# A change to a kernel

A Trainium2 kernel in Tile for eight cores. Each change is traced through the code before it is run; then its result is given, and at the end why.

## The inputs

From the reference program:

~~~python
D_MODEL = 4096
BATCH = 1
SEQ = 256
DEPTH = 1
PLE_DIM = 256
HEAD_DIM = 128
D_MIX = D_MODEL
D_GDN = D_MIX // 2
D_ATT = D_MIX - D_GDN
GDN_V_HEADS = D_GDN // HEAD_DIM
GDN_K_HEADS = GDN_V_HEADS // 2
GDN_KEY_DIM = GDN_K_HEADS * HEAD_DIM
CONV_WIDTH = 5
CONV_DIM = 2 * GDN_KEY_DIM + D_GDN
GDN_CHUNK = 64
ATT_HEADS = D_ATT // HEAD_DIM
DILATED_PATTERNS = ((128, 1), (512, 4), (2048, 16))
ROPE_THETA = 10000.0
LN_EPS = 1e-5
RMS_EPS = 1e-6
NEG_INF = -1e30
SPLITS = (GDN_KEY_DIM, GDN_KEY_DIM, D_GDN, D_GDN, 2 * GDN_V_HEADS, 2 * GDN_V_HEADS,
          D_ATT, D_ATT, D_ATT, D_ATT)
N_IN = sum(SPLITS)
SPLIT_POINTS = tuple(int(c) for c in np.cumsum(SPLITS)[:-1])
kernel_name = 'hybrid_gdn_dilated_attention_encoder_layer'
_first_inputs = setup_float32
_narrow_inputs = setup_float32
~~~

The reference program's inputs, by name, type and shape, before any split over the cores:

~~~text
x: bfloat16 [1, 256, 4096]
p: bfloat16 [1, 1, 256, 256]
w_in: bfloat16 [1, 4096, 14400]
conv_w: bfloat16 [1, 5, 4096]
a_log: bfloat16 [1, 2, 16]
dt_bias: bfloat16 [1, 2, 16]
gdn_norm_w: bfloat16 [1, 128]
w_out: bfloat16 [1, 4096, 4096]
ln1_g: bfloat16 [1, 4096]
ln1_b: bfloat16 [1, 4096]
w_ple_gate: bfloat16 [1, 4096, 4096]
w_ple_up: bfloat16 [1, 256, 4096]
ln2_g: bfloat16 [1, 4096]
ln2_b: bfloat16 [1, 4096]
~~~

## The kernel

This version passes the check below.

~~~python
import numpy as np
import ml_dtypes
import concourse.bass as bass
import concourse.tile as tile
from concourse import mybir
F32 = mybir.dt.float32
BF = mybir.dt.bfloat16
ACT = mybir.ActivationFunctionType
OP = mybir.AluOpType
AX = mybir.AxisListType
NC = 8
S = 256
D = 4096
KT = 32
ALPHA = 2.0 ** 0.25
LN_EPS = 1e-5
O_Q, O_K, O_V, O_Z, O_A = 0, 1024, 2048, 4096, 6144
O_QB, O_KB, O_VB, O_ZB = 6208, 8256, 10304, 12352
def input_shard_spec():
    w8 = ("core_a", "core_b", "hbm")
    return {
        "a_log": (None, None, w8),
        "dt_bias": (None, None, w8),
        "w_out": (None, None, w8),
        "w_ple_gate": (None, None, w8),
        "w_ple_up": (None, None, w8),
    }
def _consts():
    bf = ml_dtypes.bfloat16
    j = np.arange(128)[:, None]
    i = np.arange(128)[None, :]
    ident = (j == i)
    rot = np.zeros((128, 128))
    for d in range(64):
        rot[d + 64, d] = -1.0
        rot[d, d + 64] = 1.0
    up = (j <= i)
    lo = (j >= i)
    ones = np.ones((128, 128))
    bd32 = (j // 32 == i // 32)
    bd64 = (j // 64 == i // 64)
    parts = [ident, rot, up, ones, lo, ones]
    for d in range(2):
        st = (j < i) if d == 0 else (j > i)
        parts += [st & bd32, -1.0 * (st & bd64 & ~bd32), -1.0 * (st & ~bd64)]
    cb = np.concatenate([np.asarray(p, np.float32) for p in parts], axis=1).astype(bf)
    pos = np.arange(256, dtype=np.float32)
    inv = (1.0 / (np.float32(10000.0) ** (np.arange(64, dtype=np.float32) / 64))).astype(np.float32)
    ang = (pos[None, :] * inv[:, None]).astype(np.float32)
    cos = np.concatenate([np.cos(ang)] * 2, axis=0)
    sin = np.concatenate([np.sin(ang)] * 2, axis=0)
    sc = np.float32(128 ** -0.5)
    qi = np.arange(256)[:, None]
    kj = np.arange(256)[None, :]
    cnt = (np.abs(qi - kj) <= 64).astype(np.float32) + (qi % 4 == kj % 4) + (qi % 16 == kj % 16)
    msk = np.where(cnt > 0, np.log(np.maximum(cnt, 1)), -1e30).astype(np.float32)
    msk = msk.reshape(2, 128, 256).transpose(1, 0, 2).reshape(128, 512)
    cf = np.concatenate([cos * sc, sin * sc, cos, sin, msk], axis=1).astype(np.float32)
    sel = np.zeros((16, 256), np.float32)
    for r in range(8):
        sel[r * 2, 0:128] = 1.0 / D
        sel[r * 2 + 1, 128:256] = 1.0 / D
    return cb, cf, sel, ident.astype(np.float32).astype(bf)
def kernel(tc: tile.TileContext, ins: dict, outs: list) -> None:
    nc = tc.nc
    out = outs[0]
    cb_np, cf_np, sel_np, id_np = _consts()
    cb_d = nc.inline_tensor(cb_np, name="cbf")
    cf_d = nc.inline_tensor(cf_np, name="cfp")
    sel_d = nc.inline_tensor(sel_np, name="csel")
    id_d = nc.inline_tensor(id_np, name="cid")
    x, p, w_in, conv_w = ins["x"], ins["p"], ins["w_in"], ins["conv_w"]
    groups = [list(range(NC))]
    pid = nc.sync.partition_id()
    pidv = nc.vector.partition_id()
    from contextlib import ExitStack
    with ExitStack() as es:
        cp = es.enter_context(tc.sbuf_pool(name="const", bufs=1))
        wp = es.enter_context(tc.sbuf_pool(name="w", bufs=9))
        sp = es.enter_context(tc.sbuf_pool(name="work", bufs=1))
        pa = es.enter_context(tc.psum_pool(name="pa", bufs=2))
        pb = es.enter_context(tc.psum_pool(name="pb", bufs=4))
        pc = es.enter_context(tc.psum_pool(name="pc", bufs=2))
        def psa(shape, dt=F32):
            return pa.tile(shape, dt, name="acc", tag="acc")
        def psb(shape, dt=F32):
            return pb.tile(shape, dt, name="tmp", tag="tmp")
        def psc(shape, dt=F32):
            return pc.tile(shape, dt, name="att", tag="att")
        share = {"yall": ("xtok", 1), "gall": ("xtok", 1), "ofin": ("xT", 1), "tt": ("E", 1), "ah": ("Pm", 1), "t2": ("upo", 1),
                 "abw": ("E", 1), "abx": ("A1", 1), "xo": ("A0", 1), "tb": ("A1", 1), "tq": ("A2", 1), "cols0": ("P21", 2), "cols1": ("P21", 2), "rows0": ("P20", 2), "rows1": ("P20", 2), "wrm": ("wrm", 1), "t2b": ("ex", 2),
                 "t2t": ("pT", 1), "fin": ("zbs", 1),
                 "rstd": ("Pt0", 2), "nmr": ("Pt0", 2), "s1r2": ("Pt1", 2), "s1ga": ("Pt1", 2),
                 "mu": ("P20", 2), "var": ("P20", 2), "s2r2": ("P21", 2), "s2ga": ("P21", 2),
                 "rs": ("oT2", 1), "pTt": ("vT", 1),
                 "k2": ("k2", 1)}
        def st(shape, dt, name):
            tag, bufs = share.get(name, (name, 1))
            return sp.tile(shape, dt, name=name, tag=tag, bufs=bufs)
        ident_t = cp.tile([128, 128], BF, name="ident")
        nc.scalar.dma_start(out=ident_t[:], in_=id_d[:, :])
        ident = ident_t[:]
        one1 = cp.tile([128, 1], BF, name="one1")
        nc.vector.memset(one1[:], 1.0)
        wrm = cp.tile([128, 512], BF, name="wrm")
        nc.vector.memset(wrm[:], 0.0)
        def warm(t, n):
            for _ in range(n):
                last = nc.tensor.matmul(t[:], wrm[:, 0:128], wrm[:], start=True, stop=True)
            return last
        warm(psc([128, 512]), 7)
        xtok = st([128, 2, D], BF, "xtok")
        xv = x[0].rearrange("(b t) d -> t b d", t=128)
        def wchunk():
            return wp.tile([128, 4128], BF, name="wt", tag="wt")
        class W:
            def __init__(self, offs, width, parts=2):
                self.t = []
                for hf in range(2):
                    t = wchunk()[:, 0:4096].rearrange("p (k c) -> p k c", c=256)
                    self.t.append(t)
                self.offs, self.width, self.kk = offs, width, KT // parts
                self.parts = parts
            def load(self, i, only=None):
                k0 = i * self.kk
                t = self.t[k0 // 16]
                for n, o in enumerate(self.offs):
                    if only is not None and n != only:
                        continue
                    nc.sync.dma_start(
                        out=t[:, k0 % 16:k0 % 16 + self.kk, n * self.width:(n + 1) * self.width],
                        in_=w_in[0, k0 * 128:(k0 + self.kk) * 128, bass.ds(o, self.width)].rearrange("(k p) c -> p k c", p=128))
            def all(self):
                for i in range(self.parts):
                    self.load(i)
                return self
            def __call__(self, k, sl):
                return self.t[k // 16][:, k % 16, sl]
        w_v = W([pid * 256 + O_V], 256, parts=4)
        w_qk = W([pid * 128 + O_K, pid * 128 + O_Q], 128)
        for qd in range(4):
            nc.sync.dma_start(out=xtok[:, :, qd * 1024:(qd + 1) * 1024], in_=xv[:, :, qd * 1024:(qd + 1) * 1024])
            w_v.load(qd)
            if qd == 0:
                abw = st([128, 4, 64 + S], BF, "abw")
                wab, xs = abw[:, :, 0:64], abw[:, :, 64:64 + S]
                xo = st([128, 2, 512], BF, "xo")
                nc.sync.dma_start(out=xo[:], in_=xv[:, :, bass.ds(pid * 512, 512)])
                nc.sync.dma_start(out=wab, in_=w_in[0, bass.ds(pid * 512, 512), O_A:O_A + 64].rearrange("(k p) c -> p k c", p=128))
        cwr = st([5, 512], BF, "cwr")
        nc.sync.dma_start(out=cwr[:, 0:128], in_=conv_w[0, :, bass.ds(pid * 128, 128)])
        nc.sync.dma_start(out=cwr[:, 128:256], in_=conv_w[0, :, bass.ds(pid * 128 + 1024, 128)])
        nc.sync.dma_start(out=cwr[:, 256:512], in_=conv_w[0, :, bass.ds(pid * 256 + 2048, 256)])
        w_qk.load(0, only=0)
        w_qk.load(1, only=0)
        w_z = W([pid * 256 + O_Z], 256, parts=4).all()
        w_qk.load(0, only=1)
        cb = cp.tile([128, cb_np.shape[1]], BF, name="cb")
        nc.sync.dma_start(out=cb[:], in_=cb_d[:, :])
        w_qk.load(1, only=1)
        blk = lambda n, m=1: cb[:, n * 128:(n + m) * 128]
        rotm, up, upones, lo, ones = blk(1), blk(2), blk(2, 2), blk(4), blk(3)
        oneslo = blk(3, 2)
        mk = [[blk(6 + d * 3 + n) for n in range(3)] for d in range(2)]
        adt = st([128, 2, 4], BF, "adt")
        nc.gpsimd.dma_start(out=adt[:, 0, :], in_=ins["a_log"][0].rearrange("a b -> (a b)").partition_broadcast(128))
        nc.gpsimd.dma_start(out=adt[:, 1, :], in_=ins["dt_bias"][0].rearrange("a b -> (a b)").partition_broadcast(128))
        nwr = st([1, 128], BF, "nwr")
        nc.gpsimd.dma_start(out=nwr[:], in_=ins["gdn_norm_w"][:, :])
        lnr = st([64, 128], BF, "lnr")
        nc.gpsimd.dma_start(out=lnr[0:32, :], in_=ins["ln1_g"][0, :].rearrange("(k p) -> k p", p=128))
        nc.gpsimd.dma_start(out=lnr[32:64, :], in_=ins["ln1_b"][0, :].rearrange("(k p) -> k p", p=128))
        w_qb = W([pid * 256 + O_QB], 256).all()
        cf = cp.tile([128, cf_np.shape[1]], F32, name="cf")
        nc.sync.dma_start(out=cf[:], in_=cf_d[:, :])
        cosq, sinq, cosk, sink = [cf[:, n * 256:(n + 1) * 256] for n in range(4)]
        amask = cf[:, 1024:1536]
        xT = st([128, KT, S], BF, "xT")
        acc_v = [psa([128, S]) for _ in range(2)]
        for qd in range(4):
            for g in range(qd * 2, qd * 2 + 2):
                t = psb([128, 4, S], BF)
                for kk in range(4):
                    for b in range(2):
                        nc.tensor.transpose(t[:, kk, b * 128:(b + 1) * 128], xtok[:, b, (g * 4 + kk) * 128:(g * 4 + kk + 1) * 128], ident)
                if g % 2 == 0:
                    nc.vector.tensor_copy(xT[:, g * 4:(g + 1) * 4, :], t[:])
                else:
                    nc.scalar.copy(xT[:, g * 4:(g + 1) * 4, :], t[:])
            if qd == 1:
                t = psb([128, 4, S], BF)
                for kk in range(4):
                    for b in range(2):
                        nc.tensor.transpose(t[:, kk, b * 128:(b + 1) * 128], xo[:, b, kk * 128:(kk + 1) * 128], ident)
                nc.vector.tensor_copy(xs, t[:])
                abp = psb([128, 2, 64])
                for b in range(2):
                    for k in range(4):
                        nc.tensor.matmul(abp[:, b, :], xs[:, k, b * 128:(b + 1) * 128], wab[:, k, :], start=(k == 0), stop=(k == 3))
                abx = st([128, 2, NC, 16], F32, "abx")
                for b in range(2):
                    nc.vector.tensor_copy(abx[:, 0, :, b * 8:(b + 1) * 8].rearrange("p r (c h) -> p r c h", h=2), abp[:, b, :].rearrange("p (c r h) -> p r c h", r=NC, h=2))
                with tc.collective(replica_groups=groups, shared_outs=[abx[:, 1]], sems=1) as cc:
                    (recv,) = cc.sems
                    inc = cc.remote_dma_broadcast_einops(abx[:, 1], abx[:, 0], remote_sem=recv, rearrange="R p S f -> S p R f")
                    cc.wait_inc(recv, inc, acquire=[abx[:, 1]])
            for c in range(2):
                for k in range(qd * 8, qd * 8 + 8):
                    nc.tensor.matmul(acc_v[c][:], w_v(k, slice(c * 128, (c + 1) * 128)), xT[:, k, :], start=(k == 0), stop=(k == KT - 1))
        cwT = st([128, 4, 5], F32, "cwT")
        t = psb([128, 4, 8], BF)
        for n in range(4):
            nc.tensor.transpose(t[:, n, 0:5], cwr[:, n * 128:(n + 1) * 128], ident[0:5, 0:5])
        nc.vector.tensor_copy(cwT[:], t[:, :, 0:5])
        def proj_fm(wt, c):
            a = psa([128, S])
            for k in range(KT):
                nc.tensor.matmul(a[:], wt(k, slice(c * 128, (c + 1) * 128)), xT[:, k, :], start=(k == 0), stop=(k == KT - 1))
            return a
        ea = st([128, 4], F32, "ea")
        nc.scalar.activation(ea[:], adt[:, 0, :], ACT.Exp)
        qT = st([128, S], BF, "qT")
        kT_ = st([128, S], BF, "kT")
        vT = st([128, 2, S], BF, "vT")
        dsts = [qT[:], kT_[:], vT[:, 0, :], vT[:, 1, :]]
        def conv_silu(n, a):
            raw = sp.tile([128, S + 4], F32, name="raw", tag="raw", bufs=3)
            nc.gpsimd.memset(raw[:, 0:2], 0.0)
            nc.gpsimd.memset(raw[:, S + 2:S + 4], 0.0)
            rawc = nc.scalar.copy(raw[:, 2:S + 2], a[:])
            cv = sp.tile([128, S], F32, name="cv", tag="cv", bufs=2)
            nc.vector.tensor_scalar(cv[:], raw[:, 0:S], cwT[:, n, 0:1], None, OP.mult)
            for tp in range(1, 5):
                nc.vector.scalar_tensor_tensor(cv[:], raw[:, tp:tp + S], cwT[:, n, tp:tp + 1], cv[:], OP.mult, OP.add)
            th = sp.tile([128, S], F32, name="th", tag="th", bufs=2)
            nc.scalar.activation(th[:], cv[:], ACT.Tanh, scale=0.5)
            nc.vector.scalar_tensor_tensor(dsts[n], th[:], 1.0, cv[:], OP.add, OP.mult)
            return rawc.ins
        conv_silu(2, acc_v[0])
        conv_silu(3, acc_v[1])
        k_raw = conv_silu(1, proj_fm(w_qk, 0))
        abr = st([128, 2, 8], F32, "abr")
        nc.vector.tensor_reduce(abr[:].rearrange("p b f -> p (b f)"), abx[:, 1].rearrange("p r f -> p f r"), AX.X, OP.add)
        spi = st([128, 2, 8], F32, "spi")
        abv = abr[:].rearrange("p b (c h) -> p b c h", h=2)
        spv = spi[:].rearrange("p b (c h) -> p b c h", h=2)
        dtb = adt[:, 1, :].rearrange("p (d h) -> p d h", h=2)
        nc.vector.tensor_tensor(spv[:, :, 0:2, :], abv[:, :, 0:2, :], dtb.unsqueeze(1).to_broadcast([128, 2, 2, 2]), OP.add)
        nc.vector.tensor_scalar(spv[:, :, 2:4, :], abv[:, :, 2:4, :], -1.0, None, OP.mult)
        spe = st([128, 16], F32, "spe")
        spf = spi[:].rearrange("p b c -> p (b c)")
        with tc.issue_after(k_raw):
            nc.scalar.activation(spe[:], spf, ACT.Abs)
        nc.scalar.activation(spe[:], spe[:], ACT.Exp, scale=-1.0)
        lnin = st([128, 18], F32, "lnin")
        nc.vector.tensor_scalar(lnin[:, 0:16], spe[:], 1.0, None, OP.add)
        k2 = st([128, S], BF, "k2")
        nc.vector.tensor_tensor(k2[:], kT_[:], kT_[:], OP.mult)
        ssk = psb([128, 2])
        for b in range(2):
            nc.tensor.matmul(ssk[:, b:b + 1], k2[:, b * 128:(b + 1) * 128], one1[:], start=True, stop=True)
        nc.vector.tensor_scalar(lnin[:, 16:18], ssk[:], 4e-6, None, OP.add)
        lno = st([128, 18], F32, "lno")
        nc.scalar.activation(lno[:], lnin[:], ACT.Ln)
        spl, lnk = lno[:, 0:16], lno[:, 16:18]
        nk = st([128, 2], F32, "nk")
        nc.scalar.activation(nk[:], lnk, ACT.Exp, scale=0.5)
        sp_ = st([128, 2, 2, 4], F32, "sp_")
        nc.vector.scalar_tensor_tensor(sp_[:].rearrange("p b c h -> p (b c h)"), spf, 0.0, spl, OP.max, OP.add)
        gf = st([128, 2, 4], F32, "gf")
        ghl = st([128, 2, 2, 4], BF, "ghl")
        for b in range(2):
            nc.vector.scalar_tensor_tensor(gf[:, b, :], sp_[:, b, 0, :], -1.0, ea[:], OP.mult, OP.mult)
        nc.vector.tensor_copy(ghl[:, :, 0, :], gf[:])
        nc.vector.tensor_tensor(ghl[:, :, 1, :], gf[:], ghl[:, :, 0, :], OP.subtract)
        def silu2(a, dst):
            zz = sp.tile([128, S], F32, name="zz", tag="raw", bufs=3)
            nc.scalar.activation(zz[:], a[:], ACT.Tanh, scale=0.5)
            nc.vector.scalar_tensor_tensor(dst, zz[:], 1.0, a[:], OP.add, OP.mult)
        zs = st([128, 2, S], F32, "zs")
        for h in range(2):
            silu2(proj_fm(w_z, h), zs[:, h, :])
        conv_silu(0, proj_fm(w_qk, 1))
        gcol = psb([128, 2, 4])
        gcs = st([128, 2, 4], F32, "gcs")
        for blkj in range(2):
            for d in range(2):
                F = d
                hds = slice(d * 2, d * 2 + 2)
                mm = [(up if d == 0 else lo, blkj)]
                if blkj != F:
                    mm.append((ones, F))
                seq = [(m, lb, hl) for (m, lb) in mm for hl in range(2)]
                for n, (m, lb, hl) in enumerate(seq):
                    nc.tensor.matmul(gcol[:, blkj, hds], m, ghl[:, lb, hl, hds], start=(n == 0), stop=(n == len(seq) - 1))
        nc.vector.tensor_copy(gcs[:], gcol[:])
        ebias = st([128, 2, 4], F32, "ebias")
        for b in range(2):
            nc.vector.tensor_scalar(ebias[:, b, :], sp_[:, b, 1, :], lnk[:, b:b + 1], -1.0, OP.add, OP.mult)
        vtok = st([128, 2, 2, 128], BF, "vtok")
        t = psb([128, 2, 2, 128], BF)
        for b in range(2):
            for h in range(2):
                nc.tensor.transpose(t[:, b, h, :], vT[:, h, b * 128:(b + 1) * 128], ident)
        for b in range(2):
            nc.vector.tensor_scalar(vtok[:, b, :, :], t[:, b, :, :], nk[:, b:b + 1], None, OP.mult)
        E = st([128, 4, 2, S], BF, "E")
        for hd in range(4):
            d = hd // 2
            gr = psb([128, S])
            F = d
            for hl in range(2):
                lhs = ghl[:, F, hl, hd:hd + 1].to_broadcast([128, 128])
                nc.tensor.matmul(gr[:], lhs, upones if d == 0 else oneslo, start=(hl == 0), stop=False)
            for hl in range(2):
                lhs = ghl[:, 1 - F, hl, hd:hd + 1].to_broadcast([128, 128])
                sl = slice(128, 256) if d == 0 else slice(0, 128)
                nc.tensor.matmul(gr[:, sl], lhs, up if d == 0 else lo, start=False, stop=(hl == 1))
            ex = sp.tile([128, 2, S], F32, name="ex", tag="ex", bufs=2)
            for b in range(2):
                sl = slice(0, 256) if b == F else slice(b * 128, b * 128 + 128)
                nc.vector.tensor_scalar(ex[:, b, sl], gr[:, sl], gcs[:, b, hd:hd + 1], 0.0, OP.subtract, OP.min)
                nc.scalar.activation(E[:, hd, b, sl], ex[:, b, sl], ACT.Exp, bias=ebias[:, b, hd:hd + 1])
        q2 = st([128, S], BF, "q2")
        nc.scalar.activation(q2[:], qT[:], ACT.Square, scale=float(np.sqrt(0.065536)))
        kkp = psb([128, 4, 128])
        kqp = psb([128, 4, 128])
        for b in range(2):
            nc.tensor.matmul(kkp[:, 2 * b:2 * b + 2, :], kT_[:, b * 128:(b + 1) * 128], kT_[:], start=True, stop=True)
        for b in range(2):
            nc.tensor.matmul(kqp[:, 2 * b:2 * b + 2, :], kT_[:, b * 128:(b + 1) * 128], qT[:], start=True, stop=True)
        kk = st([128, 4, 128], BF, "kk")
        nc.scalar.copy(kk[:], kkp[:])
        kq = st([128, 4, 128], BF, "kq")
        nc.scalar.copy(kq[:], kqp[:])
        A = [st([128, 4, 2, 128], BF, f"A{n}") for n in range(3)]
        AFS = st([128, 4, 128], BF, "AFS")
        Pm = st([128, 4, 4, 128], BF, "Pm")
        for d in range(2):
            for n in range(3):
                km = sp.tile([128, 2, 128], BF, name="km", tag="km", bufs=4)
                nc.gpsimd.tensor_tensor(km[:], kk[:, 0:4:3, :], mk[d][n].unsqueeze(1).to_broadcast([128, 2, 128]), OP.mult)
                for h in range(2):
                    hd = d * 2 + h
                    Ev = E[:, hd, :, :].rearrange("p b (c i) -> p (b c) i", i=128)[:, 0:4:3, :]
                    nc.vector.tensor_tensor(A[n][:, hd, :, :], km[:], Ev, OP.mult)
            kqm = sp.tile([128, 2, 128], BF, name="kqm", tag="km", bufs=4)
            nc.gpsimd.tensor_tensor(kqm[:], kq[:, 0:4:3, :], (up if d == 0 else lo).unsqueeze(1).to_broadcast([128, 2, 128]), OP.mult)
            for h in range(2):
                hd = d * 2 + h
                F = d
                nc.vector.scalar_tensor_tensor(AFS[:, hd, :], kk[:, 1 if d == 0 else 2, :], -1.0, E[:, hd, F, (1 - F) * 128:(2 - F) * 128], OP.mult, OP.mult)
                o_ = 1 if d == 0 else 2
                nc.vector.tensor_tensor(Pm[:, hd, 0:4:3, :], kqm[:], E[:, hd, :, :].rearrange("p b (c i) -> p (b c) i", i=128)[:, 0:4:3, :], OP.mult)
                nc.vector.tensor_tensor(Pm[:, hd, o_, :], kq[:, o_, :], E[:, hd, F, (1 - F) * 128:(2 - F) * 128], OP.mult)
        cp_eng = [0]
        def evac(o, i, e=None):
            if (cp_eng[0] if e is None else e) % 2 == 0:
                nc.vector.tensor_copy(o, i)
            else:
                nc.scalar.copy(o, i)
            cp_eng[0] += 1
        P = A[0]
        Pc, Pt, Xc = [None] * 2, [None] * 2, [None] * 2
        for b in range(2):
            Pc[b] = [P[:, hd, b, :] for hd in range(4)]
            t = psb([128, 4, 128], BF)
            for hd in range(4):
                nc.tensor.transpose(t[:, hd, :], Pc[b][hd], ident)
            Pt[b] = sp.tile([128, 4, 128], BF, name="Pt", tag=f"Pt{b}", bufs=2)
            evac(Pt[b][:], t[:], b)
            Xc[b] = sp.tile([128, 4, 128], BF, name="Xc", tag=f"X{b}", bufs=2)
            for hd in range(4):
                nc.gpsimd.tensor_tensor(Xc[b][:, hd, :], ident, Pc[b][hd], OP.subtract)
        for lv in range(4):
            last = lv == 3
            for b in range(2):
                t1 = psb([128, 4, 128])
                for hd in range(4):
                    nc.tensor.matmul(t1[:, hd, :], Pc[b][hd], Pt[b][:, hd, :], start=True, stop=True)
                Pt2 = sp.tile([128, 4, 128], BF, name="Pt", tag=f"Pt{b}", bufs=2)
                evac(Pt2[:], t1[:], b)
                if not last:
                    t2 = psb([128, 4, 128])
                    for hd in range(4):
                        nc.tensor.matmul(t2[:, hd, :], Pt[b][:, hd, :], Pc[b][hd], start=True, stop=True)
                    P2 = sp.tile([128, 4, 128], BF, name="P2", tag=f"P2{b}", bufs=2)
                    evac(P2[:], t2[:], b + 1)
                    Pc[b] = [P2[:, hd, :] for hd in range(4)]
                Pt[b] = Pt2
            for b in range(2):
                t3 = psb([128, 4, 128])
                for hd in range(4):
                    nc.tensor.matmul(t3[:, hd, :], Pt[b][:, hd, :], Xc[b][:, hd, :], start=True, stop=True)
                X2 = sp.tile([128, 4, 128], BF, name="Xc", tag=f"X{b}", bufs=2)
                nc.vector.tensor_tensor(X2[:], t3[:], Xc[b][:], OP.add)
                Xc[b] = X2
        X = Xc
        def bl(hd, half):
            return half if hd < 2 else 1 - half
        def newv(nm):
            return sp.tile([128, 2, 128], BF, name=nm, tag="vv", bufs=8)
        class Stream:
            def __init__(self, d):
                self.d = d
            def mm(self, lhs, rhs, t=None, start=True, stop=True):
                if t is None:
                    t = psb([128, 2, 128])
                for h in range(2):
                    nc.tensor.matmul(t[:, h, :], lhs(self.d * 2 + h), rhs(h), start=start and h == 0, stop=stop and h == 1, skip_group_check=True)
                return t
            def ev(self, t, nm, o=None):
                if o is None:
                    o = newv(nm)
                if self.d == 0:
                    nc.vector.tensor_copy(o[:], t[:])
                else:
                    nc.scalar.copy(o[:], t[:])
                return lambda h: o[:, h, :]
        SS = [Stream(0), Stream(1)]
        dd = range(2)
        def t64(half, rhs, nm, outs=(None, None)):
            xl = lambda hd: X[bl(hd, half)][:, hd, :]
            t = [SS[d].mm(xl, rhs[d], stop=False) for d in dd]
            z = [SS[d].ev(t[d], "z") for d in dd]
            t2 = [SS[d].mm(lambda hd: A[1][:, hd, bl(hd, half), :], z[d]) for d in dd]
            r = [SS[d].ev(t2[d], "r") for d in dd]
            for d in dd:
                SS[d].mm(xl, r[d], t[d], start=False)
            return [SS[d].ev(t[d], nm, outs[d]) for d in dd]
        def minus(rhs, lhs, z, nm):
            t = [SS[d].mm(lambda hd: ident, rhs[d], stop=False) for d in dd]
            for d in dd:
                SS[d].mm(lhs, z[d], t[d], start=False)
            return [SS[d].ev(t[d], nm) for d in dd]
        def t128(half, rhs, nm):
            z = t64(half, rhs, "z64")
            dv = minus(rhs, lambda hd: A[2][:, hd, bl(hd, half), :], z, "d")
            o = st([128, 4, 128], BF, nm)
            return o, t64(half, dv, nm, [o[:, 0:2, :], o[:, 2:4, :]])
        vt = lambda b: (lambda h: vtok[:, b, h, :])
        yF, yFv = t128(0, [vt(0), vt(1)], "yF")
        rS = minus([vt(1), vt(0)], lambda hd: AFS[:, hd, :], yFv, "rS")
        yS, _ = t128(1, rS, "yS")
        w_kb = W([pid * 256 + O_KB], 256).all()
        w_vb = W([pid * 256 + O_VB], 256).all()
        w_zb = W([pid * 256 + O_ZB], 256).all()
        def wfull(src):
            ts = []
            for n in range(4):
                t = wchunk()[:, 0:4096].rearrange("p (k c) -> p k c", c=512)
                nc.sync.dma_start(out=t, in_=src[0, n * 1024:(n + 1) * 1024, :].rearrange("(k p) c -> p k c", p=128))
                ts.append(t)
            return ts
        wo = [None] * 4
        for n in range(4):
            t = wchunk()[:, 0:4096].rearrange("p (k c) -> p k c", c=512)
            nc.sync.dma_start(out=t, in_=ins["w_out"][0, n * 1024:(n + 1) * 1024, :].rearrange("(k p) c -> p k c", p=128))
            wo[n] = t
        g2r = st([32, 128], BF, "g2r")
        nc.sync.dma_start(out=g2r[:], in_=ins["ln2_g"][0, :].rearrange("(c p) -> c p", p=128))
        ptok = st([128, 2, 256], BF, "ptok")
        nc.sync.dma_start(out=ptok[:], in_=p[0, 0].rearrange("(b t) k -> t b k", t=128))
        wup = st([128, 2, 512], BF, "wup")
        nc.sync.dma_start(out=wup[:], in_=ins["w_ple_up"][0].rearrange("(k p) c -> p k c", p=128))
        sel = cp.tile([16, 256], F32, name="sel")
        nc.sync.dma_start(out=sel[:], in_=sel_d[:, :])
        wg = wfull(ins["w_ple_gate"])
        gb4 = wchunk()
        nc.gpsimd.memset(gb4[:], 0.0)
        for n in range(4):
            nc.sync.dma_start(out=gb4[n:n + 1, 0:D], in_=ins["ln2_g" if n < 2 else "ln2_b"][:, :])
        nwT = st([128, 1], F32, "nwT")
        gT = st([128, 64], F32, "gT")
        t = psb([128, 66], BF)
        nc.tensor.transpose(t[:, 0:64], lnr[:], ident[0:64, 0:64])
        nc.vector.tensor_copy(gT[:], t[:, 0:64])
        t = psb([128, 2], BF)
        nc.tensor.transpose(t[:, 0:1], nwr[:], ident[0:1, 0:1])
        nc.vector.tensor_scalar(nwT[:], t[:, 0:1], 0.5, None, OP.mult)
        op_ = psb([128, 2, S])
        for h in range(2):
            Pv = lambda hd: Pm[:, hd, :, :].rearrange("p (b c) i -> p b (c i)", b=2)
            nc.tensor.matmul(op_[:, h, :], yF[:, h, :], Pv(h)[:, 0, :], start=True, stop=False)
            nc.tensor.matmul(op_[:, h, :], yF[:, 2 + h, :], Pv(2 + h)[:, 1, :], start=False, stop=False)
            nc.tensor.matmul(op_[:, h, 128:256], yS[:, h, :], Pv(h)[:, 1, 128:256], start=False, stop=False)
            nc.tensor.matmul(op_[:, h, 0:128], yS[:, 2 + h, :], Pv(2 + h)[:, 0, 0:128], start=False, stop=True)
        oT = st([128, 2, S], F32, "oT")
        nc.vector.tensor_copy(oT[:], op_[:])
        o2 = st([128, 2, S], BF, "o2")
        nc.scalar.activation(o2[:], oT[:], ACT.Square)
        ms = psb([128, 2, S])
        for h in range(2):
            nc.tensor.matmul(ms[:, h, :], ones, o2[:, h, :], start=True, stop=False)
            nc.tensor.matmul(ms[:, h, :], ones, q2[:], start=False, stop=True)
        rs = st([128, 2, S], F32, "rs")
        nc.vector.tensor_scalar(rs[:], ms[:], 1.0 / 128, 512e-6 * 4e-6, OP.mult, OP.add)
        nc.scalar.activation(rs[:], rs[:], ACT.Ln)
        nc.scalar.activation(rs[:], rs[:], ACT.Exp, scale=-0.5)
        on = st([128, 2, S], F32, "on")
        nc.vector.scalar_tensor_tensor(on[:], oT[:], nwT[:], rs[:], OP.mult, OP.mult)
        yall = st([128, 2, NC, 2, S], BF, "yall")
        def gather(dst, src):
            with tc.collective(replica_groups=groups, shared_outs=[dst], sems=1) as cc:
                (recv,) = cc.sems
                inc = cc.remote_dma_broadcast_einops(dst, src, remote_sem=recv, repeat="R p f -> S p R f")
                cc.wait_inc(recv, 16, acquire=[dst])
        yg = st([128, 2, S], BF, "yg")
        nc.vector.tensor_tensor(yg[:], on[:], zs[:], OP.mult)
        gather(yall[:, 0].rearrange("p r h s -> p r (h s)"), yg[:].rearrange("p h s -> p (h s)"))
        qr = st([128, 2, S], BF, "qr")
        kr = st([128, 2, S], BF, "kr")
        for (wt, dst, cs, sn) in ((w_qb, qr, cosq, sinq), (w_kb, kr, cosk, sink)):
            for h in range(2):
                a = proj_fm(wt, h)
                rb = sp.tile([128, S], BF, name="rb", tag="rb", bufs=2)
                nc.scalar.copy(rb[:], a[:])
                t = psc([128, S])
                nc.tensor.matmul(t[:], rotm, rb[:], start=True, stop=True)
                c1 = sp.tile([128, S], F32, name="c1", tag="cv", bufs=2)
                nc.vector.tensor_tensor(c1[:], a[:], cs, OP.mult)
                c2 = sp.tile([128, S], F32, name="c2", tag="th", bufs=2)
                nc.vector.tensor_tensor(c2[:], t[:], sn, OP.mult)
                nc.vector.tensor_tensor(dst[:, h, :], c1[:], c2[:], OP.add)
        vb = st([128, 2, 256], BF, "vb")
        for b in range(2):
            a = psa([128, 256])
            for k in range(KT):
                nc.tensor.matmul(a[:], xT[:, k, b * 128:(b + 1) * 128], w_vb(k, slice(0, 256)), start=(k == 0), stop=(k == KT - 1))
            nc.scalar.copy(vb[:, b, :], a[:])
        mx = st([128, 4], F32, "mx")
        nmx = st([128, 4], F32, "nmx")
        den = st([128, 4], F32, "den")
        rden = st([128, 4], F32, "rden")
        pT = st([128, 2, 2, S], BF, "pT")
        es_ = []
        for h in range(2):
            for qt in range(2):
                n = h * 2 + qt
                t = psc([128, S])
                nc.tensor.matmul(t[:], qr[:, h, qt * 128:(qt + 1) * 128], kr[:, h, :], start=True, stop=True)
                lg = sp.tile([128, S], F32, name="lg", tag="lg", bufs=4)
                nc.vector.tensor_tensor_reduce(lg[:], t[:], amask[:, qt * 256:(qt + 1) * 256], 1.0, -3e38, OP.add, OP.max, mx[:, n:n + 1])
                nc.vector.tensor_scalar(nmx[:, n:n + 1], mx[:, n:n + 1], -1.0, None, OP.mult)
                e = sp.tile([128, S], BF, name="e", tag="e", bufs=4)
                nc.scalar.activation(e[:], lg[:], ACT.Exp, bias=nmx[:, n:n + 1], accum_out=den[:, n:n + 1])
                nc.vector.reciprocal(rden[:, n:n + 1], den[:, n:n + 1])
                nc.vector.tensor_scalar(e[:], e[:], rden[:, n:n + 1], 0.5, OP.mult, OP.mult)
                es_.append(e)
        for h in range(2):
            t = psc([128, 2, S], BF)
            for qt in range(2):
                for b in range(2):
                    nc.tensor.transpose(t[:, b, qt * 128:(qt + 1) * 128], es_[h * 2 + qt][:, b * 128:(b + 1) * 128], ident)
            evac(pT[:, h], t[:])
        pTt = st([128, 2, S], BF, "pTt")
        t = psb([128, 2, S], BF)
        for kk in range(2):
            for b in range(2):
                nc.tensor.transpose(t[:, kk, b * 128:(b + 1) * 128], ptok[:, b, kk * 128:(kk + 1) * 128], ident)
        nc.vector.tensor_copy(pTt[:], t[:])
        zbs = st([128, 2, S], F32, "zbs")
        for h in range(2):
            silu2(proj_fm(w_zb, h), zbs[:, h, :])
        ya = st([128, 2, S], BF, "ya")
        for h in range(2):
            t = psc([128, S])
            for b in range(2):
                nc.tensor.matmul(t[:], vb[:, b, h * 128:(h + 1) * 128], pT[:, h, b, :], start=(b == 0), stop=(b == 1))
            nc.vector.tensor_tensor(ya[:, h, :], t[:], zbs[:, h, :], OP.mult)
        gather(yall[:, 1].rearrange("p r h s -> p r (h s)"), ya[:].rearrange("p h s -> p (h s)"))
        upT = st([128, 4, S], F32, "upT")
        for c in range(4):
            t = psb([128, S])
            for kk in range(2):
                nc.tensor.matmul(t[:], wup[:, kk, c * 128:(c + 1) * 128], pTt[:, kk, :], start=(kk == 0), stop=(kk == 1))
            nc.scalar.mul(upT[:, c, :], t[:], 0.5)
        g2T = st([128, 32], BF, "g2T")
        t = psb([128, 32], BF)
        nc.tensor.transpose(t[:], g2r[:], ident[0:32, 0:32])
        nc.vector.tensor_copy(g2T[:], t[:])
        dg = wchunk()[:, 0:4096].rearrange("p (k e) -> p k e", e=128)
        for k in range(0, KT, 4):
            nc.vector.tensor_tensor(dg[:, k:k + 4, :], ident.unsqueeze(1).to_broadcast([128, 4, 128]), g2T[:, k:k + 4].unsqueeze(2).to_broadcast([128, 4, 128]), OP.mult)
        go = st([128, 4], F32, "go")
        bo = st([128, 4], F32, "bo")
        nc.vector.tensor_copy(go[:], gT[:, bass.ds(pidv * 4, 4)])
        nc.vector.tensor_copy(bo[:], gT[:, bass.ds(pidv * 4 + 32, 4)])
        accs = [psa([128, S]) if n < 2 else psb([128, S]) for n in range(4)]
        for hf in (0, 1):
            for c in range(4):
                for k in range(16):
                    nc.tensor.matmul(accs[c][:], wo[hf * 2 + k // 8][:, k % 8, c * 128:(c + 1) * 128], yall[:, hf, k // 2, k % 2, :], start=(hf == 0 and k == 0), stop=(hf == 1 and k == 15))
        tt = st([128, 4, S], F32, "tt")
        tb = st([128, 4, S], BF, "tb")
        tq = st([128, 4, S], BF, "tq")
        uall = []
        for hp in range(2):
            ub = sp.tile([128, 2, 258], BF, name="ub", tag="ub", bufs=2)
            for c2 in range(2):
                c = hp * 2 + c2
                nc.vector.scalar_tensor_tensor(tt[:, c, :], xT[:, bass.ds(pidv * 4 + c, 1), :].rearrange("p a s -> p (a s)"), ALPHA, accs[c][:], OP.mult, OP.add)
                nc.scalar.mul(ub[:, c2, 2:258], tt[:, c, :], go[:, c:c + 1])
                nc.gpsimd.tensor_copy(ub[:, c2, 0:1], go[:, c:c + 1])
                nc.gpsimd.tensor_copy(ub[:, c2, 1:2], bo[:, c:c + 1])
            ua = wchunk()[:].rearrange("p (r f) -> p r f", r=NC)
            uall.append(ua.rearrange("p r (h s) -> p r h s", h=2))
            if hp == 0:
                gather(ua, ub[:].rearrange("p h s -> p (h s)"))
        oh = st([128, 3], BF, "oh")
        nc.gpsimd.memset(oh[:], 0.0)
        nc.gpsimd.memset(oh[:, 1:2], 1.0)
        r = psb([2, S])
        for c in range(4):
            nc.vector.tensor_copy(tb[:, c, :], tt[:, c, :])
            nc.scalar.activation(tq[:, c, :], tt[:, c, :], ACT.Square)
            for n, src in enumerate((tb, tq)):
                nc.tensor.matmul(r[:], oh[:, 1 - n:3 - n], src[:, c, :], start=(n == 0 and c == 0), stop=(n == 1 and c == 3))
        rows2 = st([2, S], F32, "s1r2")
        nc.vector.tensor_copy(rows2[:], r[:])
        ga = st([16, S], F32, "s1ga")
        with tc.collective(replica_groups=groups, shared_outs=[ua, ga[:]], sems=2) as cc:
            rc0, rc1 = cc.sems
            cc.remote_dma_broadcast_einops(ua, ub[:].rearrange("p h s -> p (h s)"), remote_sem=rc0, repeat="R p f -> S p R f")
            cc.remote_dma_broadcast_einops(ga[:], rows2[:], remote_sem=rc1, repeat="R p f -> S (R p) f")
            cc.wait_inc(rc0, 16, acquire=[ua])
            cc.wait_inc(rc1, 16, acquire=[ga[:]])
        tld = st([128, 1], F32, "tld")
        nc.scalar.activation(tld[:], one1[:], ACT.Sqrt)
        ga_ = st([128, 4], F32, "ga_")
        ba_ = st([128, 4], F32, "ba_")
        nc.vector.tensor_scalar(ga_[:], go[:], ALPHA, None, OP.mult)
        nc.vector.tensor_scalar(ba_[:], bo[:], ALPHA, None, OP.mult)
        for c in range(4):
            nc.scalar.mul(tt[:, c, :], tt[:, c, :], ga_[:, c:c + 1])
        ohd = st([128, 3], BF, "ohd")
        nc.gpsimd.memset(ohd[:], 1.0 / D)
        nc.gpsimd.memset(ohd[:, 0:1], -1.0 / D)
        gacc = [psc([128, 258]) if n < 2 else psa([128, 258]) for n in range(4)]
        def gate_mm(hp, c, sl=slice(0, 258)):
            for r in range(NC):
                for h in range(2):
                    k = r * 4 + hp * 2 + h
                    mm = nc.tensor.matmul(gacc[c][:, sl], wg[k // 8][:, k % 8, c * 128:(c + 1) * 128], uall[hp][:, r, h, sl], start=(hp == 0 and r == 0 and h == 0), stop=(hp == 1 and r == 7 and h == 1), skip_group_check=True)
            return mm
        gate_mm(0, 0)
        gate_mm(0, 1)
        stp = psb([128, 2, S])
        for n in range(2):
            sel_mm = nc.tensor.matmul(stp[:, n, :], sel[:, n * 128:128 + n * 128], ga[:], start=True, stop=True)
        mu = st([128, S], F32, "mu")
        nc.vector.tensor_copy(mu[:], stp[:, 0, :])
        var = st([128, S], F32, "var")
        nc.vector.tensor_tensor(var[:], mu[:], mu[:], OP.mult)
        nc.vector.tensor_tensor(var[:], stp[:, 1, :], var[:], OP.subtract)
        nc.vector.tensor_scalar(var[:], var[:], 0.0, LN_EPS, OP.max, OP.add)
        rstd = st([128, S], F32, "rstd")
        nc.scalar.activation(rstd[:], var[:], ACT.Sqrt)
        nc.scalar.activation(tld[:], one1[:], ACT.Tanh)
        nc.vector.reciprocal(rstd[:], rstd[:])
        nmr = st([128, S], F32, "nmr")
        nc.vector.scalar_tensor_tensor(nmr[:], mu[:], -1.0, rstd[:], OP.mult, OP.mult)
        ah = st([128, 4, S], F32, "ah")
        for c in range(4):
            ml = sp.tile([128, S], F32, name="ml", tag="cv", bufs=2)
            nc.gpsimd.tensor_scalar(ml[:], nmr[:], ga_[:, c:c + 1], ba_[:, c:c + 1], OP.mult, OP.add)
            nc.vector.tensor_tensor(ah[:, c, :], tt[:, c, :], rstd[:], OP.mult)
            nc.vector.tensor_tensor(ah[:, c, :], ah[:, c, :], ml[:], OP.add)
        HALF = [slice(0, 128), slice(128, 256)]
        ITEMS = [(0, slice(0, 256)), (1, slice(0, 256)), (2, slice(0, 256)), (3, HALF[0]), (3, HALF[1])]
        t2bt = st([128, 4, S], BF, "t2b")
        t2b = [t2bt[:, c, sl] for c, sl in ITEMS]
        last = {}
        def q(fn, *a, **kw):
            eng = fn.__self__
            with ExitStack() as o:
                if eng in last:
                    o.enter_context(tc.issue_after(last[eng]))
                r = fn(*a, **kw)
            last[eng] = r.ins
            return r
        V, A, T = nc.vector, nc.scalar, nc.tensor
        with tc.issue_after(sel_mm.ins):
            gate_mm(0, 2)
            gate_mm(0, 3)
            for c in range(3):
                gate_mm(1, c)
            gate_mm(1, 3, slice(0, 130))
            last[T] = gate_mm(1, 3, slice(130, 258)).ins
        gallt = st([128, 4, NC * S], BF, "gall")
        gall = [gallt[:, n].rearrange("p (r s) -> p r s", r=NC) for n in range(3)]
        gall += [gallt[:, 3, n * 1024:(n + 1) * 1024].rearrange("p (r s) -> p r s", r=NC) for n in range(2)]
        st2 = [psb([128, 3]) for _ in range(2)]
        dmy = psb([128, 512])
        def dummies(n):
            for _ in range(n):
                q(T.matmul, dmy[:], wrm[:, 0:128], wrm[:], start=True, stop=True)
        dummies(6)
        sall = [st([128, NC, 3], F32, f"sall{b}") for b in range(2)]
        sloc = [st([128, 3], F32, f"sloc{b}") for b in range(2)]
        cols = [st([128, 128], BF, f"cols{b}") for b in range(2)]
        for b in range(2):
            nc.gpsimd.memset(cols[b][:], 0.0)
        cgb, hb, gps, tqs = {}, {}, {}, {}
        def p1a(n):
            c, sl = ITEMS[n]
            if n < 4:
                cgb[c] = sp.tile([128, 2], F32, name="cgb", tag="cgb", bufs=2)
                q(V.tensor_copy, cgb[c][:], gacc[c][:, 0:2])
                hb[c] = sp.tile([128, 1], F32, name="hb", tag="hb", bufs=2)
                nc.gpsimd.tensor_scalar(hb[c][:], cgb[c][:, 1:2], 0.5, None, OP.mult)
            gps[n] = sp.tile([128, S], F32, name="gp", tag="lg", bufs=4)[:, 0:sl.stop - sl.start]
            q(V.tensor_tensor, gps[n], gacc[c][:, 2 + sl.start:2 + sl.stop], rstd[:, sl], OP.mult)
        def p1b(n):
            c, sl = ITEMS[n]
            q(V.scalar_tensor_tensor, gps[n], nmr[:, sl], cgb[c][:, 0:1], gps[n], OP.mult, OP.add)
            q(A.activation, gps[n], gps[n], ACT.Tanh, bias=hb[c][:], scale=0.5)
        def p2(n):
            c, sl = ITEMS[n]
            q(V.scalar_tensor_tensor, gps[n], gps[n], 1.0, upT[:, c, sl], OP.add, OP.mult)
            q(V.tensor_tensor, t2b[n], gps[n], ah[:, c, sl], OP.add)
            tqs[n] = sp.tile([128, S], BF, name="t2q", tag="e", bufs=4)[:, 0:sl.stop - sl.start]
        def sq(n):
            q(A.activation, tqs[n], t2b[n], ACT.Square)
        def stats(n):
            c, sl = ITEMS[n]
            for b in range(2):
                if HALF[b].start < sl.start or HALF[b].stop > sl.stop:
                    continue
                ts_ = slice(HALF[b].start - sl.start, HALF[b].stop - sl.start)
                for src, m in ((t2b[n], slice(0, 2)), (tqs[n], slice(2, 3))):
                    q(T.matmul, st2[b][:, m], src[:, ts_], ohd[:, m], start=c == 0 and m.start == 0, stop=c == 3 and m.start == 2, skip_group_check=True)
        p1a(0)
        p1b(0)
        for n in range(3):
            p1a(n + 1)
            p2(n)
            p1b(n + 1)
            sq(n)
        p1a(4)
        p1b(4)
        p2(3)
        sq(3)
        p2(4)
        sq(4)
        stats(0)
        stats(1)
        dummies(3)
        stats(2)
        dummies(1)
        stats(3)
        q(V.tensor_copy, sloc[0][:], st2[0][:])
        dummies(1)
        stats(4)
        dummies(2)
        q(V.tensor_copy, sloc[1][:], st2[1][:])
        pieces = [(gall[0], t2b[0]), (gall[1], t2b[1]), (gall[2], t2b[2]), (gall[3], t2b[3]), (sall[0][:], sloc[0][:]), (gall[4], t2b[4]), (sall[1][:], sloc[1][:])]
        with tc.collective(replica_groups=groups, shared_outs=[dst for dst, _ in pieces], sems=len(pieces)) as cc:
            for n, (dst, src) in enumerate(pieces):
                cc.remote_dma_broadcast_einops(dst, src, remote_sem=cc.sems[n], repeat="R p f -> S p R f")
            for n, (dst, src) in enumerate(pieces):
                cc.wait_inc(cc.sems[n], 16, acquire=[dst])
        ofin = st([128, 2, D], BF, "ofin")
        NPRE = 7
        aps = {}
        def pre(n, cs=range(4)):
            b, r = divmod(n, NC)
            if n not in aps:
                aps[n] = (psa, psc, psa, psc, psb, psb, psb)[n % 7]([128, 4, 128])
            for c in cs:
                lhsT = gall[c][:, r, HALF[b]] if c < 3 else gall[3 + b][:, r, :]
                q(T.matmul, aps[n][:, c, :], lhsT, dg[:, r * 4 + c, :], start=c == 0, stop=False, skip_group_check=True)
        ss = [st([128, 3], F32, f"ss{b}") for b in range(2)]
        v2 = [st([128, 1], F32, f"v2{b}") for b in range(2)]
        sd = [st([128, 1], F32, f"sd{b}") for b in range(2)]
        r2 = [st([128, 1], F32, f"rr2{b}") for b in range(2)]
        rows = [st([128, 128], BF, f"rows{b}") for b in range(2)]
        def chain_a(b):
            q(V.tensor_reduce, ss[b][:], sall[b][:].rearrange("p r k -> p k r"), AX.X, OP.add)
            nmu, mu2, msq = ss[b][:, 0:1], ss[b][:, 1:2], ss[b][:, 2:3]
            q(V.scalar_tensor_tensor, v2[b][:], nmu, mu2, msq, OP.mult, OP.add)
            q(V.tensor_copy, cols[b][:, 0:1], nmu)
            q(V.tensor_scalar, v2[b][:], v2[b][:], 0.0, LN_EPS, OP.max, OP.add)
            q(V.tensor_tensor, cols[b][:, 1:2], nmu, cols[b][:, 0:1], OP.subtract)
        def chain_b(b):
            q(A.activation, sd[b][:], v2[b][:], ACT.Sqrt)
            q(A.activation, cols[b][:, 2:3], v2[b][:], ACT.Sqrt)
        def chain_c(b):
            q(V.tensor_tensor, cols[b][:, 3:4], sd[b][:], cols[b][:, 2:3], OP.subtract)
            q(V.reciprocal, r2[b][:], sd[b][:])
        def chain_d(b):
            q(T.transpose, tT[:, b, :], cols[b][:], ident)
        def chain_e(b):
            q(V.tensor_copy, rows[b][:], tT[:, b, :])
        def k4(n):
            b, r = divmod(n, NC)
            q(T.matmul, aps[n][:], rows[b][:], gb4[:, r * 512:(r + 1) * 512], start=False, stop=True, skip_group_check=True)
        def fin(n):
            b, r = divmod(n, NC)
            sl = slice(r * 512, (r + 1) * 512)
            av = aps[n][:].rearrange("p c e -> p (c e)")
            if r % 2 == 0 or n == 3:
                q(A.activation, ofin[:, b, sl], av, ACT.Copy, scale=r2[b][:])
            else:
                q(V.tensor_scalar, ofin[:, b, sl], av, r2[b][:], None, OP.mult)
            if n > 1:
                sl = slice((r - 1) * 512, (r + 1) * 512)
            if r % 2 or n < 2:
                nc.sync.dma_start(out=out[0, b * 128:(b + 1) * 128, sl], in_=ofin[:, b, sl])
        for c in range(4):
            for n in range(NPRE):
                pre(n, [c])
        tT = psb([128, 2, 128], BF)
        chain_a(0)
        chain_b(0)
        chain_c(0)
        chain_d(0)
        chain_e(0)
        chain_a(1)
        for n in range(6):
            k4(n)
        fin(0)
        chain_b(1)
        fin(1)
        chain_c(1)
        chain_d(1)
        k4(6)
        for n in range(2, 6):
            fin(n)
            if n == 4:
                chain_e(1)
        pre(7)
        k4(7)
        pre(8)
        fin(6)
        fin(7)
        for n in range(8, 16):
            if n < 15:
                pre(n + 1)
            k4(n)
            fin(n)
~~~

## The check

Each version is built for the chip and then run in the instruction-level simulator with its race detector on. The run must end, and the outputs must be finite and agree with the reference within bounds. A version can fail by a data race, a semaphore race, a deadlock, NaN or inf, wrong values, a read of memory that it has not written, or a refusal by the build. The simulator fills memory that was never written with NaN and refuses most reads of bytes that still belong to an earlier tile. Tile gives a tile its slot at its first write; tiles of one tag take their slots in the order in which the code first writes them, while other ready work may be reordered; a deadlock over slots is found when the kernel is built. The race detector takes semaphore waits and drains, with what follows from them, as order. Queue order serves between TensorE's matmuls and transposes, except in the row-tile case below; on another engine it does not order a compute instruction's write after an earlier compute instruction's read, whatever the distance. It also counts as data races, when nothing orders them, two engines on one PSUM bank and 32-partition quadrant, reads included; two matmuls from different row tiles of one tiling mode into one bank and quadrant; and two Pool instructions in which different Q7 cores both read or both write the same 16 partitions, the cores being counted from each operand's start partition. A wait on an engine's compute instruction covers its earlier compute instructions. Most reads of SBUF or PSUM bytes last written under another tensor's name are refused, padding included.

## Change 1, to the kernel above

~~~diff
--- before.py
+++ after.py
@@ -625,8 +625,6 @@
             cc.remote_dma_broadcast_einops(ga[:], rows2[:], remote_sem=rc1, repeat="R p f -> S (R p) f")
             cc.wait_inc(rc0, 16, acquire=[ua])
             cc.wait_inc(rc1, 16, acquire=[ga[:]])
-        tld = st([128, 1], F32, "tld")
-        nc.scalar.activation(tld[:], one1[:], ACT.Sqrt)
         ga_ = st([128, 4], F32, "ga_")
         ba_ = st([128, 4], F32, "ba_")
         nc.vector.tensor_scalar(ga_[:], go[:], ALPHA, None, OP.mult)
@@ -655,17 +653,17 @@
         nc.vector.tensor_tensor(var[:], stp[:, 1, :], var[:], OP.subtract)
         nc.vector.tensor_scalar(var[:], var[:], 0.0, LN_EPS, OP.max, OP.add)
         rstd = st([128, S], F32, "rstd")
-        nc.scalar.activation(rstd[:], var[:], ACT.Sqrt)
-        nc.scalar.activation(tld[:], one1[:], ACT.Tanh)
-        nc.vector.reciprocal(rstd[:], rstd[:])
+        nc.scalar.activation(rstd[:], var[:], ACT.Ln)
+        nc.scalar.activation(rstd[:], rstd[:], ACT.Exp, scale=-0.5)
         nmr = st([128, S], F32, "nmr")
         nc.vector.scalar_tensor_tensor(nmr[:], mu[:], -1.0, rstd[:], OP.mult, OP.mult)
         ah = st([128, 4, S], F32, "ah")
+        ah_ops = {}
         for c in range(4):
             ml = sp.tile([128, S], F32, name="ml", tag="cv", bufs=2)
-            nc.gpsimd.tensor_scalar(ml[:], nmr[:], ga_[:, c:c + 1], ba_[:, c:c + 1], OP.mult, OP.add)
+            nc.scalar.activation(ml[:], nmr[:], ACT.Identity, scale=ga_[:, c:c + 1], bias=ba_[:, c:c + 1])
             nc.vector.tensor_tensor(ah[:, c, :], tt[:, c, :], rstd[:], OP.mult)
-            nc.vector.tensor_tensor(ah[:, c, :], ah[:, c, :], ml[:], OP.add)
+            (nc.vector if c == 0 else nc.gpsimd).tensor_tensor(ah[:, c, :], ah[:, c, :], ml[:], OP.add)
         HALF = [slice(0, 128), slice(128, 256)]
         ITEMS = [(0, slice(0, 256)), (1, slice(0, 256)), (2, slice(0, 256)), (3, HALF[0]), (3, HALF[1])]
         t2bt = st([128, 4, S], BF, "t2b")
@@ -690,12 +688,13 @@
         gallt = st([128, 4, NC * S], BF, "gall")
         gall = [gallt[:, n].rearrange("p (r s) -> p r s", r=NC) for n in range(3)]
         gall += [gallt[:, 3, n * 1024:(n + 1) * 1024].rearrange("p (r s) -> p r s", r=NC) for n in range(2)]
-        st2 = [psb([128, 3]) for _ in range(2)]
+        st2t = psb([128, 2, 4])
+        st2 = [st2t[:, b, 0:3] for b in range(2)]
         dmy = psb([128, 512])
         def dummies(n):
             for _ in range(n):
                 q(T.matmul, dmy[:], wrm[:, 0:128], wrm[:], start=True, stop=True)
-        dummies(6)
+        dummies(3)
         sall = [st([128, NC, 3], F32, f"sall{b}") for b in range(2)]
         sloc = [st([128, 3], F32, f"sloc{b}") for b in range(2)]
         cols = [st([128, 128], BF, f"cols{b}") for b in range(2)]
@@ -729,7 +728,7 @@
                     continue
                 ts_ = slice(HALF[b].start - sl.start, HALF[b].stop - sl.start)
                 for src, m in ((t2b[n], slice(0, 2)), (tqs[n], slice(2, 3))):
-                    q(T.matmul, st2[b][:, m], src[:, ts_], ohd[:, m], start=c == 0 and m.start == 0, stop=c == 3 and m.start == 2, skip_group_check=True)
+                    q(T.matmul, st2[b][:, m], src[:, ts_], ohd[:, m], start=c == 0 and b == 0 and m.start == 0, stop=c == 3 and b == 1 and m.start == 2, skip_group_check=True)
         p1a(0)
         p1b(0)
         for n in range(3):
@@ -743,23 +742,6 @@
         sq(3)
         p2(4)
         sq(4)
-        stats(0)
-        stats(1)
-        dummies(3)
-        stats(2)
-        dummies(1)
-        stats(3)
-        q(V.tensor_copy, sloc[0][:], st2[0][:])
-        dummies(1)
-        stats(4)
-        dummies(2)
-        q(V.tensor_copy, sloc[1][:], st2[1][:])
-        pieces = [(gall[0], t2b[0]), (gall[1], t2b[1]), (gall[2], t2b[2]), (gall[3], t2b[3]), (sall[0][:], sloc[0][:]), (gall[4], t2b[4]), (sall[1][:], sloc[1][:])]
-        with tc.collective(replica_groups=groups, shared_outs=[dst for dst, _ in pieces], sems=len(pieces)) as cc:
-            for n, (dst, src) in enumerate(pieces):
-                cc.remote_dma_broadcast_einops(dst, src, remote_sem=cc.sems[n], repeat="R p f -> S p R f")
-            for n, (dst, src) in enumerate(pieces):
-                cc.wait_inc(cc.sems[n], 16, acquire=[dst])
         ofin = st([128, 2, D], BF, "ofin")
         NPRE = 7
         aps = {}
@@ -807,9 +789,41 @@
                 sl = slice((r - 1) * 512, (r + 1) * 512)
             if r % 2 or n < 2:
                 nc.sync.dma_start(out=out[0, b * 128:(b + 1) * 128, sl], in_=ofin[:, b, sl])
-        for c in range(4):
-            for n in range(NPRE):
-                pre(n, [c])
+        early = (1, 3, 4, 5, 0, 2)
+        pieces = [(gall[0], t2b[0]), (gall[1], t2b[1]), (gall[2], t2b[2]), (gall[3], t2b[3]), (sall[0][:], sloc[0][:]), (gall[4], t2b[4]), (sall[1][:], sloc[1][:])]
+        with tc.collective(replica_groups=groups, shared_outs=[dst for dst, _ in pieces], sems=len(pieces)) as cc:
+            def bc(n):
+                cc.remote_dma_broadcast_einops(*pieces[n], remote_sem=cc.sems[n], repeat="R p f -> S p R f")
+            def arrive(n):
+                cc.wait_inc(cc.sems[n], 16, acquire=[pieces[n][0]])
+            for n in range(4):
+                bc(n)
+            for n in range(4):
+                arrive(n)
+            for n in early:
+                pre(n, [0])
+            stats(0)
+            stats(1)
+            for n in early:
+                pre(n, [1])
+            stats(2)
+            dummies(1)
+            stats(3)
+            q(V.tensor_copy, sloc[0][:], st2[0])
+            bc(4)
+            bc(5)
+            dummies(1)
+            stats(4)
+            q(V.tensor_copy, sloc[1][:], st2[1])
+            bc(6)
+            for n in range(4, 7):
+                arrive(n)
+        for n in early:
+            pre(n, [2])
+        pre(6, range(3))
+        for n in range(NPRE):
+            pre(n, [3])
+        dummies(1)
         tT = psb([128, 2, 128], BF)
         chain_a(0)
         chain_b(0)
~~~

### Trace

**Step 1. Hunks in order.**
- H1 drops `tld` (SBUF, own tag) and its Sqrt activation.
- H2 computes `rstd` by Ln and then Exp with scale -0.5. `ml` (tag cv, 2 slots) moves from Pool to ScalarE. The `ah` add moves to Pool for c = 1..3. An unused dict `ah_ops` appears.
- H3 replaces two PSUM statistics tiles (pool pb, tag tmp, 4 slots) by one, `st2t` [128,2,4], with `st2[b]` as views. `dummies(6)` becomes 3.
- H4 changes the start and stop flags in `stats`.
- H5 removes the block of statistics, sends and waits.
- H6 writes that block again after the helper functions, with matmuls into `aps` inside the collective and the tile order `early`.

**Step 2. H1 and H2, names and values.** The only other use of `tld` was the Tanh line, which goes too. `var` has been through `OP.max, OP.add` with 0.0 and LN_EPS, so Ln sees at least 1e-5. Exp(-0.5 ln v) is v^-0.5, which is what Sqrt followed by reciprocal gave. The pair is Ln and then Exp with scale -0.5, like the one on `rs`. The Trainium skill's ScalarE page gives exp an error of some hundred ULP, far below bf16 rounding. No NaN arises.

**Step 3. `ml` and `ah`.** `activation(ml, nmr, Identity, scale=ga_, bias=ba_)` gives nmr·ga_ + ba_, as the Pool instruction did. The Trainium skill's ScalarE page allows per-partition pointers for both scale and bias. `ga_` and `ba_` are written earlier by VectorE.

Could the Pool add touch PSUM? Its operands are `ah` and `ml`, both SBUF, so no. All its operands start at partition 0, so each Q7 core keeps to its own 16 partitions. Slots of tag cv: c=0 and c=1 fill both; c=2 waits for the VectorE add of c=0; c=3 waits for the Pool add of c=1. Those adds need only `tt`, `rstd` and their own `ml`, so no cycle forms. `p2` reads `ah[:, c, sl]` after the Pool write, and Tile makes that edge.

**Step 4. `st2t` and the written-bits.** `stats(0)`: c=0, b=0, m=0:2 has start True and clears the bits of the bank; columns 0:2 are written. m=2:3 has start False on a clear bit and overwrites. b=1 lands on columns 4:6 and 6:7, start False, bits clear, so it overwrites. `stats(1)` and `stats(2)` accumulate. `stats(3)` is c=3 with sl 0:128, so b=0 only; `stats(4)` is b=1 only and carries the stop.

Does anything else clear this bank meanwhile? Each `pre` with c == 0 clears its own `aps` bank and `dmy` has its own, since live PSUM tiles never share a bank. The order among the matmuls is fixed by `q`, each behind `last[T]`. The sums are right.

**Step 5. Reading half of the bank before the group stops.** `q(V.tensor_copy, sloc[0][:], st2[0])` reads columns 0:3 before `stats(4)` writes columns 4:7 in the same bank. Is that a PSUM conflict? Both belong to one tensor, `st2t`, and Tile serializes any same-bank pair of two engines within a tensor. So the copy waits for `stats(3)`, and `stats(4)` waits for the copy. Reading an unstopped group also occurs in `t64`, where `ev(t[d], "z")` reads after `stop=False`, with `skip_group_check=True` on the matmuls there as in `stats`; the Trainium skill's PSUM page says that the hardware allows a synchronised read of a partial sum.

**Step 6. Slots of tag tmp.** First writes after `stp`: `dmy`, then `aps[4]`, `aps[5]`, then `st2t`, `aps[6]`, `tT`. The four preceding tiles are `accs[2]`, `accs[3]`, `r`, `stp`, all with readers done earlier (`tt`, `rows2`, `mu`, `var`). So `dmy`, `aps[4]`, `aps[5]`, `st2t` fill the four slots.

`aps[6]` needs a fifth: `st2t` ends at the copy to `sloc[1]`, which precedes `pre(6, range(3))`. `tT` needs one more: `dmy` ends at `dummies(1)` just above `tT = psb(...)`. Had `aps[6]` been in `early`, the slots would have run out; it is not.

**Step 7. psa and psc.** `early` is (1, 3, 4, 5, 0, 2). `aps[1]`, `aps[3]` take the psc slots of `gacc[0]`, `gacc[1]`; `aps[0]`, `aps[2]` take those of `gacc[2]`, `gacc[3]`, last read in `p1a(4)`. That is before the collective and on VectorE, waiting on no later matmul. `aps[7]` follows `fin(0)` and `fin(2)`.

**Step 8. Coverage of `pre`.** Tiles 0..5 get c=0, 1, 2 from the `early` loops, tile 6 gets 0..2 at once, then c=3 for all seven. Every tile gets c=0 first, with start. c=3 for n<7 reads `gall[3]`, arrived. c=0..3 read `gall[0]`..`gall[3]`, all acquired by `arrive(0..3)`.

**Step 9. Tag e: five squares, four slots.** `tqs[n]` uses tag e with `bufs=4`. `sq(4)` writes the fifth tile, so it waits for `tqs[0]`, read last by `stats(0)`. That matmul now stands inside the collective, behind `pre(n, [0])`, hence behind the arrival of `gall[0]`. Does this close a loop? `bc(0)`..`bc(3)` need `t2b[0]`..`t2b[3]`, written by VectorE in `p2`; `p2` does not wait on `sq`. So bc 0..3 go out, arrivals follow, `pre`, `stats(0)`, `sq(4)`, then `stats(4)`. There is no cycle by data.

A cycle would appear if Tile treated the collective as one indivisible unit: `stats(4)` inside needs `sq(4)` outside, which needs `stats(0)` inside. The printed lines do not show how `tc.collective` is scheduled.

**Step 10. Waits across cores.** Each core issues bc 0..3 before any wait, so `arrive(0..3)` finds all eight sends. `bc(4)` needs `sloc[0]`, thus `stats(3)`, thus arrivals 0..3 only. `bc(6)` needs `sloc[1]`. The waits 4..6 come last. Each semaphore has one send per core and one wait of 16, so no different increments meet one wait. `chain_a(0)` reads `sall[0]` after `arrive(4)`; `pre(8)` reads `gall[4]` after `arrive(5)`.

While `gall[4]` is still arriving, the early matmuls read other bytes of `gallt`, so there is no overlap.

**Step 11. Weighing.** The arithmetic, flags, slots and semaphores hold. The riskiest new access is the `sloc[0]` copy beside `stats(4)` in one bank, closed by both being views of `st2t`. The remaining doubt is step 9: a slot deadlock, should the collective be indivisible. The forecast is a pass, with deadlock as the leading alternative.

Verdict before the run: it passes the check (chance of passing: 75 in 100).

### Result

The version passed the check.

## Why change 1 passed

A near version read memory that it had not written, or went out of bounds:

~~~text
concourse.bass_interp.WorkerFailure: Worker process crashed during simulation: 1 (exit code 1), 2 (exit code 1), 3 (exit code 1), 4 (exit code 1), 6 (exit code 1), 7 (exit code 1)
Worker 1 raised RuntimeError: Attempt to read data for sbuf tensor sloc0_1923 (id: 227) accessed memory that's uninitialized
(The other workers' errors are in this exception's `raised`, and on stderr.)
~~~

From that version to this one:

~~~diff
--- before.py
+++ after.py
@@ -743,10 +743,4 @@
         p2(4)
         sq(4)
-        pieces = [(gall[0], t2b[0]), (gall[1], t2b[1]), (gall[2], t2b[2]), (gall[3], t2b[3]), (sall[0][:], sloc[0][:]), (gall[4], t2b[4]), (sall[1][:], sloc[1][:])]
-        with tc.collective(replica_groups=groups, shared_outs=[dst for dst, _ in pieces], sems=len(pieces)) as cc:
-            for n, (dst, src) in enumerate(pieces):
-                cc.remote_dma_broadcast_einops(dst, src, remote_sem=cc.sems[n], repeat="R p f -> S p R f")
-            for n, (dst, src) in enumerate(pieces):
-                cc.wait_inc(cc.sems[n], 16, acquire=[dst])
         ofin = st([128, 2, D], BF, "ofin")
         NPRE = 7
@@ -797,17 +791,32 @@
                 nc.sync.dma_start(out=out[0, b * 128:(b + 1) * 128, sl], in_=ofin[:, b, sl])
         early = (1, 3, 4, 5, 0, 2)
-        for n in early:
-            pre(n, [0])
-        stats(0)
-        stats(1)
-        for n in early:
-            pre(n, [1])
-        stats(2)
-        dummies(1)
-        stats(3)
-        q(V.tensor_copy, sloc[0][:], st2[0])
-        dummies(1)
-        stats(4)
-        q(V.tensor_copy, sloc[1][:], st2[1])
+        pieces = [(gall[0], t2b[0]), (gall[1], t2b[1]), (gall[2], t2b[2]), (gall[3], t2b[3]), (sall[0][:], sloc[0][:]), (gall[4], t2b[4]), (sall[1][:], sloc[1][:])]
+        with tc.collective(replica_groups=groups, shared_outs=[dst for dst, _ in pieces], sems=len(pieces)) as cc:
+            def bc(n):
+                cc.remote_dma_broadcast_einops(*pieces[n], remote_sem=cc.sems[n], repeat="R p f -> S p R f")
+            def arrive(n):
+                cc.wait_inc(cc.sems[n], 16, acquire=[pieces[n][0]])
+            for n in range(4):
+                bc(n)
+            for n in range(4):
+                arrive(n)
+            for n in early:
+                pre(n, [0])
+            stats(0)
+            stats(1)
+            for n in early:
+                pre(n, [1])
+            stats(2)
+            dummies(1)
+            stats(3)
+            q(V.tensor_copy, sloc[0][:], st2[0])
+            bc(4)
+            bc(5)
+            dummies(1)
+            stats(4)
+            q(V.tensor_copy, sloc[1][:], st2[1])
+            bc(6)
+            for n in range(4, 7):
+                arrive(n)
         for n in early:
             pre(n, [2])
~~~

The easiest place to break was the source of the statistics sends. `pieces` names `sloc[0]` and `sloc[1]`, and `stats` now runs after the first sends. Tile takes dependences in the order the code is written: a send written before its source's first write has no producer to wait for.

The near version did that. It sent all seven pieces in one loop, and the two `q(V.tensor_copy, sloc[...]...)` lines came after it. Its message, a read of uninitialized `sloc0_1923`, names the buffer and not the reader. The only reader of `sloc[0]` in the code is the broadcast of `pieces[4]`.

Here `q(V.tensor_copy, sloc[0][:], st2[0])` stands before `bc(4)`, and the copy to `sloc[1]` before `bc(6)`. In the kernel before the change both copies preceded the collective.

The matmuls placed between the announcements and `bc(4)` stall no send for ever: `bc(0)` to `bc(3)` are written ahead of them and wait for no arrival. `cc.wait_inc` by default only declares a count. Later accesses to the acquired buffers wait, so `pre(n, [0])` waits for `gall[0]`, and `bc(4)` for its copy.

The rule comes from the message and the order of the printed lines.

On a chip. No chip run of this version is shown, and a pass in the simulator leaves that open.

The trace in hindsight. Right. Step 10 decided it: "`bc(4)` needs `sloc[0]`, thus `stats(3)`", and `bc(6)` likewise needs the second copy. It did not raise a send written ahead of its source, the fault of the near version, as a suspicion. The recount of the tmp slots in step 6 (`dmy`, `aps[4]`, `aps[5]`, `st2t`), the flags in step 4 and the five squares over four slots in step 9 holds. Two sentences are too broad, and neither changes the outcome. In step 9, "`p2` does not wait on `sq`" is false as written: `q` puts the Tanh of `p1b(2)`, `p1b(3)` and `p1b(4)` behind `sq(0)`, `sq(1)` and `sq(2)` on ScalarE, so `p2(2)` to `p2(4)` do follow those squares; none follows `sq(4)`, so no loop closes. In step 10, "thus arrivals 0..3 only" names too many: the matmuls ahead of `stats(3)` read `gall[0]` and `gall[1]` alone, and `arrive` itself holds no engine, so `bc(4)` needs arrivals 0 and 1. Step 9 left open whether the collective is indivisible, a point resting on unprinted lines; the build and run ended, so no deadlock arose there.

To carry over. When work that produces a send's source is moved relative to a collective, check for every source in the send list that its first write stands before that send in the code, since a later write gives the send nothing to wait for.
